# A change to a kernel

A Trainium2 kernel in raw Bass. Each change is traced through the code before it is run; then its result is given, and at the end why.

## The inputs

From the reference program:

~~~python
D_MODEL = 1024
BATCH = 1
SEQ = 512
DEPTH = 2
DEC_BATCH = 8
DEC_SEQ = 8
PAST_LEN = 4096
PAGE_SIZE = 128
N_MIXERS = 2
N_A_LAYERS = (DEPTH + 1) // 2
N_B_LAYERS = DEPTH // 2
CHUNK = 128
A_HEADS = 4
A_WIDTH = 3 * D_MODEL
A_HEAD_DIM = A_WIDTH // A_HEADS
CONV_WIDTH = 3
B_WIDTH = D_MODEL
N_GROUPS = 4
EXPERTS_PER_GROUP = 4
N_EXPERTS = N_GROUPS * EXPERTS_PER_GROUP
TOP_K_INNER = 2
D_EXPERT = D_MODEL // 4
PLE_DIM = 256
LN_EPS = 1e-5
DEEPNORM_ALPHA = (2 * DEPTH) ** 0.25
DEEPNORM_BETA = (8 * DEPTH) ** -0.25
kernel_name = "hybrid_chunkgmlp_shortconv_hmoe_step"
_drawn_inputs = setup_inputs
def setup_inputs(seed: int = 0) -> dict:
    key = jax.random.key(seed)
    ks = jax.random.split(key, 32)
    f32 = jnp.float32
    def nrm(k, shape, scale):
        return jax.random.normal(k, shape, f32) * scale
    return {
        "x_prompt": nrm(ks[0], (BATCH, SEQ, D_MODEL), 1.0),
        "x_sample": nrm(ks[1], (DEC_BATCH, DEC_SEQ, D_MODEL), 1.0),
        "state_conv": nrm(ks[2], (N_B_LAYERS, DEC_BATCH, CONV_WIDTH - 1, B_WIDTH), 1.0),
        "p_prompt": nrm(ks[3], (DEPTH, BATCH, SEQ, PLE_DIM), 1.0),
        "p_sample": nrm(ks[4], (DEPTH, DEC_BATCH, DEC_SEQ, PLE_DIM), 1.0),
        "a_w_in": nrm(ks[5], (N_A_LAYERS, D_MODEL, 2 * A_WIDTH), D_MODEL ** -0.5),
        "a_b_in": nrm(ks[6], (N_A_LAYERS, 2 * A_WIDTH), 0.02),
        "a_ln_g": 1.0 + nrm(ks[7], (N_A_LAYERS, A_WIDTH), 0.05),
        "a_ln_b": nrm(ks[8], (N_A_LAYERS, A_WIDTH), 0.02),
        "a_w_s": nrm(ks[9], (N_A_LAYERS, A_HEADS, CHUNK, CHUNK), 0.5 * CHUNK ** -0.5),
        "a_b_s": 1.0 + nrm(ks[10], (N_A_LAYERS, A_HEADS, CHUNK), 0.1),
        "a_w_out": nrm(ks[11], (N_A_LAYERS, A_WIDTH, D_MODEL), DEEPNORM_BETA * A_WIDTH ** -0.5),
        "b_w_in": nrm(ks[12], (N_B_LAYERS, D_MODEL, 3 * B_WIDTH), D_MODEL ** -0.5),
        "b_conv_w": nrm(ks[13], (N_B_LAYERS, CONV_WIDTH, B_WIDTH), CONV_WIDTH ** -0.5),
        "b_w_out": nrm(ks[14], (N_B_LAYERS, B_WIDTH, D_MODEL), DEEPNORM_BETA * B_WIDTH ** -0.5),
        "ln1_g": 1.0 + nrm(ks[15], (DEPTH, D_MODEL), 0.05),
        "ln1_b": nrm(ks[16], (DEPTH, D_MODEL), 0.02),
        "ln2_g": 1.0 + nrm(ks[17], (DEPTH, D_MODEL), 0.05),
        "ln2_b": nrm(ks[18], (DEPTH, D_MODEL), 0.02),
        "moe_w_group": nrm(ks[19], (DEPTH, D_MODEL, N_GROUPS), D_MODEL ** -0.5),
        "moe_b_group": nrm(ks[20], (DEPTH, N_GROUPS), 0.01),
        "moe_w_expert": nrm(ks[21], (DEPTH, D_MODEL, N_EXPERTS), D_MODEL ** -0.5),
        "moe_b_expert": nrm(ks[22], (DEPTH, N_EXPERTS), 0.01),
        "moe_w_gate_up": nrm(ks[23], (DEPTH, N_EXPERTS, D_MODEL, 2 * D_EXPERT), D_MODEL ** -0.5),
        "moe_w_down": nrm(ks[24], (DEPTH, N_EXPERTS, D_EXPERT, D_MODEL), DEEPNORM_BETA * D_EXPERT ** -0.5),
        "ple_w_gate": nrm(ks[25], (DEPTH, D_MODEL, D_MODEL), D_MODEL ** -0.5),
        "ple_b_gate": nrm(ks[26], (DEPTH, D_MODEL), 0.02),
        "ple_w_proj": nrm(ks[27], (DEPTH, PLE_DIM, D_MODEL), DEEPNORM_BETA * PLE_DIM ** -0.5),
    }
def setup_inputs(seed=0):
    import zlib
    import numpy as np
    out = dict(_drawn_inputs(seed))
    spreads = {}
    factors = {'a_ln_b': 2.884, 'moe_b_group': 24.546, 'moe_b_expert': 20.254, 'ple_b_gate': 8.0}
    for name, (base, spread) in spreads.items():
        noise = np.random.default_rng([zlib.crc32(name.encode()), seed]).standard_normal(out[name].shape)
        drawn = base * np.exp(spread * noise) if base else spread * noise
        out[name] = __import__('jax').numpy.asarray(drawn.astype(out[name].dtype))
    for name, factor in factors.items():
        out[name] = (out[name] * factor).astype(out[name].dtype)
    return out
~~~

## The kernel

This version passes the check below. Parts that the changes do not touch are left out, as marked.

~~~python
import concourse.bass as bass
from concourse import mybir
from contextlib import ExitStack
P = 128
D = 1024
KT = D // P
TP, TS = 512, 64
T = TP + TS
NT = 5
HALF = T // 2
AW = 3072
NH = 4
NE = 16
F = 256
PLE = 256
# ... lines 16 to 47 left out
class Chain:
    def __init__(self, eng, sem):
        self.eng, self.sem, self.base, self.k, self.it, self.per = eng, sem, 0, 0, 0, 0
# ... lines 51 to 55 left out
    def link(self, ins):
        self.k += 1
        ins.then_inc(self.sem, 1)
        self.eng.wait_ge(self.sem, self.base + self.k + (self.it * self.per if self.per else 0))
def trunk(nc, x_in, outs):
# ... lines 61 to 99 left out
    ident = new("ident", [P, P])
    below = new("below", [P, P])
    ones = new("ones", [P, P])
# ... lines 103 to 117 left out
    wtop = new("top_weights", [P, 2, NT])
# ... lines 119 to 122 left out
    xtok = at("x_tok", [P, NT, D], f32, S0)
# ... lines 124 to 153 left out
    p_tok = xh("p_tok", [P, NT, PLE], f32, 8192)
# ... lines 155 to 179 left out
    m16 = rtile(NT, NE)
# ... lines 181 to 186 left out
    mpre = rtile(NT + 1, NE)
# ... lines 188 to 201 left out
    def yrows(i, n, k):
        return yg3[0:n, k, :] if i % 4 == 3 else yg[0:n, i % 4, k, :]
    ctx = ExitStack()
    with ctx:
        ps = ctx.enter_context(nc.psum_tensor("ps", [P, 8, 512], f32))
        def sem(name):
            return ctx.enter_context(nc.semaphore(name))
        wld = [sem(f"w_loaded{j}") for j in range(4)]
        x_ld, small_ld, ws_ld, bv_ld = sem("x_loaded"), sem("small_loaded"), sem("ws_loaded"), sem("v_bias_loaded")
        blk_ld, bsl_ld = sem("blocks_loaded"), sem("bias_low_loaded")
        vc_ld, ln_ld, p_ld, wr_ld, past_ld = sem("v_cols_loaded"), sem("ln_loaded"), sem("p_loaded"), sem("router_loaded"), sem("past_loaded")
        xg_ld = [sem("x_gathered0"), sem("x_gathered1")]
        yg_ld = [sem(f"y_gathered{j}") for j in range(4)]
        ov_ld, ovx_ld = [sem("ovf_w0"), sem("ovf_w1")], [sem("ovf_x0"), sem("ovf_x1")]
        hi_done, split_done = sem("w_hi_done"), sem("w_split_done")
        eu_used = sem("expert_unit_used")
        mt_done = sem("pair_done")
        const_ok, cols_ok, ws_t, ws_cp, ws_ok = sem("consts_ready"), sem("cols_ready"), sem("ws_turned"), sem("ws_copied"), sem("ws_ready")
        bs_ok, bsh_ok, bsl_ok, ones_ok = sem("bias_spread"), sem("bias_high"), sem("bias_low"), sem("ones_ready")
        tr_done, tr_free = sem("turned"), sem("turned_free")
        xT_ok, xhi_ok, xlo_ok = sem("xT_ready"), sem("xhi_ready"), sem("xlo_ready")
        vps_done, vz_done, vg_done, vs_done, v_st = sem("v_product"), sem("v_biased"), sem("v_gelu"), sem("v_stats_done"), [sem("v_stored0"), sem("v_stored1")]
        vn_ok, vstate_st, sg_done, gm_done = sem("v_normed"), sem("v_state_stored"), sem("gate_product"), sem("g_done")
        u_done, gh_done, gl_done = sem("u_done"), sem("g_hi_done"), sem("g_lo_done")
        o_done = sem("out_added")
        pp_done = sem("ple_proj_copied")
        st_ok, sq_ok, rs_ok, nz_ok, ng_ok, nb_ok = sem("stats_ready"), sem("std_ready"), sem("rstd_ready"), sem("normed"), sem("norm_scaled"), sem("norm_done")
        x_st = sem("x_stored")
# ... lines 230 to 236 stand in the diff
        ov = [{n: sem(f"ovf_{n}{l}") for n in ("turned", "copied", "gu", "silu", "a", "aturned", "acopied", "y", "ycopied", "stored")} for l in range(DEPTH)]
        sg_ok, pe_ok = sem("gate_ready"), sem("layer_done")
        c_ok, cx_ok = sem("c_copied"), sem("cx_ready")
        past_t, past_ok, last_ok, last_t, last_cp, cs_st = sem("past_turned"), sem("past_ready"), sem("last_ready"), sem("last_turned"), sem("last_copied"), sem("conv_state_stored")
        out_cp, out_st = sem("rows_copied"), [sem("rows_stored0"), sem("rows_stored1")]
        dch, pch = sem("vector_chain"), sem("pool_chain")
        block = ctx.enter_context(nc.Block())
        def tok(i):
            return P if i < NT - 1 else TS
        def w8(w, j, k, c0, n=P):
            return w[:, j, k * 256 + c0:k * 256 + c0 + n]
        def w4(w, j, k, c0, n=P):
            return w[:, j, k * 512 + c0:k * 512 + c0 + n]
        def xk(x, k, c0, n):
            return x[:, k * T + c0:k * T + c0 + n]
        def pair(par):
            return ps[:, 2 * par:2 * par + 2, 0:HALF]
# ... lines 254 to 289 left out
        def _(sp):
# ... lines 291 to 300 left out
            sp.dma_start(xtok[:, 0:4, :], x_prompt).then_inc(x_ld, 16)
            sp.dma_start(xtok[0:TS, 4, :], x_sample).then_inc(x_ld, 16)
# ... lines 303 to 363 left out
            for i in range(NT):
                sp.wait_ge(out_cp, i + 1)
                dst = y_prompt[:, i, :] if i < 4 else y_sample
                sp.dma_start(dst, o_sb[0:tok(i), i % 2, :]).then_inc(out_st[i % 2], 16)
# ... lines 368 to 370 left out
        def _(pool):
# ... lines 372 to 380 left out
            ch.link(pool.memset(ident[:, :], 0.0))
            pool.memset(ones[:, :], 1.0)
            pool.memset(below[:, :], 1.0)
            pool.memset(eps[:, :], EPS)
            ch.link(pool.memset(xT[:, KT * T:], 0.0))
            ch.link(pool.memset(xtok[TS:P, 4, :], 0.0))
            ch.link(pool.memset(wss[:, :, :], 0.0))
            pool.affine_select(out=ident[:, :], in_=ident[:, :], compare_op=ALU.not_equal, fill=1.0, base=0,
                               pattern=[[-1, P]], channel_multiplier=1)
            pool.affine_select(out=below[:, :], in_=below[:, :], compare_op=ALU.is_gt, fill=0.0, base=0,
# ... lines 391 to 441 left out
            for l in range(DEPTH):
                pool.wait_ge(mt_done, M_P[l] - KT)
                ln_load(x_in["ln1_g"][l:l + 1, :], x_in["ln1_b"][l:l + 1, :])
                pool.dma_start(p_tok[:, 0:4, :], x_in["p_prompt"][l, 0].rearrange("(i p) d -> p i d", p=P)).then_inc(p_ld, 16)
                pool.dma_start(p_tok[0:TS, 4, :], x_in["p_sample"][l].rearrange("b s d -> (b s) d")).then_inc(p_ld, 16)
# ... lines 447 to 450 left out
                for i in range(NT):
                    pool.wait_ge(ng_ok, NT * l + i + 1)
                    pool.tensor_tensor(xtok[:, i, :], xtok[:, i, :], lnp[:, 1, :], ALU.add).then_inc(nb_ok, 1)
                    pool.wait_ge(nb_ok, NT * l + i + 1)
                    pool.dma_start(x_dram[l][P * i:P * i + tok(i), :], xtok[0:tok(i), i, :]).then_inc(x_st, 16)
# ... lines 456 to 463 left out
                    gather(s)
                n = pool.value_load(n_ovf[0:1, 0:1], min_val=0, max_val=OVF)
                with pool.If(n > 0):
                    o = ov[l]
                    pool.wait_ge(xtp, 2 * NE * (l + 1))
                    for i in range(OVF):
                        if i:
                            pool.wait_ge(o["turned"], i)
                        pool.indirect_dma_start(out=xg[:, 0, :], out_offset=None, in_=x_dram[l][:, :],
                                                in_offset=bass.IndirectOffsetOnAxis(ap=idx[:, NE + i:NE + i + 1], axis=0)).then_inc(ovx_ld[l], 16)
                    pool.wait_ge(o["stored"], 16 * OVF)
                pool.wait_ge(y_st, 16 * NE * (l + 1))
                pool.wait_ge(etl_ok, 2 * NE * (l + 1))
                pool.wait_ge(eu_used, EU * (l + 1))
                def norm2(rows):
                    for i in range(NT):
                        if i >= 4:
                            pool.wait_ge(st_ok, 2 * NT * l + NT + i - 3)
# ... lines 482 to 487 stand in the diff
                    norm2(NE * CAP)
                if l == 0:
                    pool.wait_ge(pe_ok, KT)
                    pool.dma_start(past[:, :], x_in["state_conv"][0].rearrange("b w d -> (b w) d")).then_inc(past_ld, 16)
                    pool.wait_ge(last_cp, 1)
                    pool.dma_start(conv_state_p, last_o[0:2, :]).then_inc(cs_st, 16)
                    pool.dma_start(conv_state_s, last_o[2:18, :]).then_inc(cs_st, 16)
                    pool.wait_ge(cs_st, 32)
        @block.scalar
        def _(act):
            def hi(d, it=0, step=0):
                j = d % 4
                n = 512 if U_P[0] <= d < U_E[0] or U_P[1] <= d < U_E[1] else UNIT
                assert step % 4 == 0
                act.wait_ge(wld[j], it * (4 * step) + loads_of_slot(d))
                wait_used(act, d, it, step)
                act.activation(whi[:, j, 0:n], raw[:, j, 0:n], ACT.Copy).then_inc(hi_done, 1)
            for i in range(NT):
                act.wait_ge(tr_done, TR_IN + i + 1)
                b = turned_bank(TR_IN + i)
                src = ps[:, b:b + 2, :].rearrange("p b (k t) -> p (b k) t", t=P)[:, :, 0:tok(i)]
                dst = xT[:, 0:KT * T].rearrange("p (k t) -> p k t", t=T)[:, :, P * i:P * i + tok(i)]
                act.activation(dst, src, ACT.Copy).then_inc(tr_free, 1)
                act.wait_ge(tr_free, TR_IN + i + 1)
                act.activation(xhi[:, 0:KT * T].rearrange("p (k t) -> p k t", t=T)[:, :, P * i:P * i + tok(i)], dst,
                               ACT.Copy).then_inc(xhi_ok, 1)
                if i == 1:
                    hi(0)
            act.activation(xhi[:, KT * T:], xT[:, KT * T:], ACT.Copy).then_inc(xhi_ok, 1)
# ... lines 517 to 519 left out
            act.activation(bsx[0:1, :, :], bss[:, :, :], ACT.Copy).then_inc(bsh_ok, 1)
            act.wait_ge(const_ok, 1)
            act.activation(ones_r[:, :], ones[:, :], ACT.Copy).then_inc(ones_ok, 1)
# ... lines 523 to 537 left out
            def a_round(r, it, step, split):
                for fl in range(ROUND):
# ... lines 540 to 547 left out
                    act.activation(ghi[:, fl, :], gf[:, fl % 2, :], ACT.Copy).then_inc(gh_done, 1)
                split(2)
                split(3)
            a_round(0, 0, 0, lambda j: hi(U_A + j + AHEAD))
            with act.Fori(0, AR - 2) as it:
                a_round(1, it, 1, lambda j: hi(U_A + 4 + j + AHEAD, it, 4))
            a_round(AR - 1, 0, 0, lambda j: hi(U_P[0] - 4 + j + AHEAD))
            def norm_tile(l, which, i):
                n = 2 * NT * l + NT * which + i
                act.wait_ge(st_ok, n + 1)
                act.activation(rstd[:, i:i + 1], mv[:, i, 1:2], ACT.Sqrt, bias=eps[:, 0:1]).then_inc(sq_ok, 1)
                act.wait_ge(rs_ok, 1 + n + 1)
                if which == 0:
                    b = turned_bank(TR_N1[l] + i)
                    dst, src = xtok[:, i, :].rearrange("p (b t) -> p b t", b=2), ps[:, b:b + 2, :]
                else:
                    dst, src = xtok[:, i, :], xtok[:, i, :]
                act.activation(dst, src, ACT.Identity, bias=nmr[:, i:i + 1], scale=rstd[:, i:i + 1]).then_inc(nz_ok, 1)
            for l in range(DEPTH):
                norm_tile(l, 0, 0)
                norm_tile(l, 0, 1)
# ... lines 569 to 575 stand in the diff
                    act.activation(halves(ppT[:, mo, :]), pair(mo % 2), ACT.Copy).then_inc(pp_done, 1)
                def router_rows(i):
                    act.wait_ge(r_turn, NT * l + i + 1)
                    if i >= 2:
                        act.wait_ge(r_mm, NT * l + i - 1)
                    act.activation(x1T[i % 2][:, :, :].rearrange("p (b k) t -> p b (k t)", b=2), ps[:, 2:4, :],
                                   ACT.Copy).then_inc(r_cp, 1)
                proj_out(0)
                proj_out(1)
                norm_tile(l, 0, 2)
                proj_out(2)
                proj_out(3)
                norm_tile(l, 0, 3)
                norm_tile(l, 0, 4)
                for i in range(NT):
                    router_rows(i)
                    if 1 <= i < 3:
                        hi(U_E[l] + i - 1)
# ... lines 594 to 601 left out
                def xT_hi(s, it=0, step=0):
                    q = it * (2 * step) + 2 * (NE * l + s)
                    for b in range(2):
                        act.wait_ge(xtp, q + (b + 1))
                        act.activation(eTh[:, 512 * b:512 * b + 512], ps[:, 2 + b, :], ACT.Copy).then_inc(eth_ok, 1)
                def y_out(s, it=0, step=0):
# ... lines 608 to 611 left out
                    act.activation(y_sb[:, :].rearrange("p (b t) -> p b t", b=2), ps[:, 4:6, :], ACT.Copy).then_inc(y_cp, 1)
# ... lines 613 to 617 left out
                def moe_step(s, it=0, step=0):
# ... lines 619 to 630 left out
                    if s < NE:
                        act.wait_ge(at_ok, q + 1)
                        act.activation(aTh[:, :], ps[:, 1, 0:F], ACT.Copy).then_inc(ath_ok, 1)
                act.wait_ge(x_st, 16 * NT * (l + 1))
                act.activation(xtok[:, :, :], xtok[:, :, :], ACT.Copy, scale=ALPHA).then_inc(xs_ok, 1)
# ... lines 636 to 645 left out
                with act.If(n > 0):
                    o = ov[l]
                    act.wait_ge(y_st, 16 * NE * (l + 1))
                    with act.Fori(0, OVF) as i:
                        act.wait_ge(o["turned"], i + 1)
                        act.activation(eTf[:, :].rearrange("p (b t) -> p b t", b=2), ps[:, 2:4, :], ACT.Copy).then_inc(o["copied"], 1)
                        act.wait_ge(o["gu"], i + 1)
                        act.activation(act_a[:, 0, :], ps[:, 0, 0:F], ACT.Silu).then_inc(o["silu"], 1)
                        act.wait_ge(o["aturned"], i + 1)
                        act.activation(aTf[:, :], ps[:, 1, 0:F], ACT.Copy).then_inc(o["acopied"], 1)
                        act.wait_ge(o["y"], i + 1)
                        act.activation(y_sb[:, :].rearrange("p (b t) -> p b t", b=2), ps[:, 4:6, :], ACT.Copy).then_inc(o["ycopied"], 1)
                        act.wait_ge(o["ycopied"], i + 1)
                        act.dma_start(y_dram[l][ds(i * P + NE * P, P), :], y_sb[:, :]).then_inc(o["stored"], 16)
                        act.wait_ge(o["stored"], i * 16 + 16)
                for j in range(AHEAD):
                    hi(U_G[l] + j)
                def n2_cols(i):
                    b = turned_bank(TR_N2[l] + i)
                    act.wait_ge(tr_done, TR_N2[l] + i + 1)
# ... lines 666 to 675 stand in the diff
                    for k in range(KT):
                        if wait_sem is xT_ok:
                            act.wait_ge(xT_ok, value + k)
                        act.activation(xk(xhi, k, 0, T), xk(xT, k, 0, T), ACT.Copy).then_inc(xhi_ok, 1)
                x_hi(xT_ok, KT * l + 1)
                for j in range(4):
                    if U_G[l] + j + AHEAD < U_END:
                        hi(U_G[l] + j + AHEAD)
                    for m in range(2):
                        mo = 2 * j + m
                        act.wait_ge(mt_done, M_G[l] + mo + 1)
                        if mo >= 2:
                            act.wait_ge(pe_ok, KT * l + mo - 1)
                        act.activation(halves(sgm[:, m, :]), pair(m), ACT.Sigmoid,
                                       bias=cols[:, C_BG + KT * l + mo:C_BG + KT * l + mo + 1]).then_inc(sg_ok, 1)
                if l == 0:
                    act.wait_ge(mt_done, M_G[0] + KT)
                    x_hi(pe_ok, KT)
                    for jj in range(4):
                        for m in range(2):
# ... lines 696 to 698 left out
                            act.activation(halves(c_sb[:, m, :]), pair(m), ACT.Copy).then_inc(c_ok, 1)
                        hi(U_CH + 2 * jj + AHEAD)
                        hi(U_CH + 2 * jj + 1 + AHEAD)
                    for r in range(BR):
                        for fl in range(ROUND):
                            q = ROUND * (AR + r) + fl
                            act.wait_ge(gm_done, q + 1)
                            act.activation(ghi[:, fl, :], gf[:, fl % 2, :], ACT.Copy).then_inc(gh_done, 1)
                            hi(U_B + 4 * r + fl + AHEAD)
                        if r == 0:
                            act.wait_ge(last_t, 1)
                            act.activation(last_o[:, :].rearrange("p (b t) -> p b t", b=2), ps[0:18, 6:8, :],
                                           ACT.Copy).then_inc(last_cp, 1)
            for i in range(NT):
# ... lines 713 to 716 left out
                act.activation(o_sb[:, i % 2, :].rearrange("p (b t) -> p b t", b=2), ps[:, b:b + 2, :],
                               ACT.Copy).then_inc(out_cp, 1)
        @block.vector
        def _(dve):
# ... lines 721 to 726 left out
            for i in range(NT):
                v = [x[:, 0:KT * T].rearrange("p (k t) -> p k t", t=T)[:, :, P * i:P * i + tok(i)] for x in (xlo, xT, xhi)]
# ... lines 729 to 751 left out
            def v_unit(n, j, it=0, step=0):
                if n >= 2 or step:
                    dve.wait_ge(v_st[j % 2], it * (16 * step) + (n // 2) * 32)
                for i in range(NT):
                    dve.wait_ge(vps_done, it * (NT * step) + (NT * n + i + 1))
                    dve.tensor_tensor(vst[:, j % 2, i, :], ps[:, (NT * n + i) % 4, 0:256],
                                      bvb[:, ds(it * (256 * step) + 256 * n, 256)], ALU.add).then_inc(vz_done, 1)
# ... lines 759 to 776 left out
            dve.tensor_scalar(rstd[:, :], mv[:, :, 1], EPS, None, ALU.add).then_inc(rs_ok, 1)
# ... lines 778 to 780 left out
            def v_norm(i):
                t = tok(i)
                ch.link(dve.tensor_scalar(vc[0:t, i, :], vc[0:t, i, :], rstd[0:t, i:i + 1], nmr[0:t, i:i + 1], ALU.mult, ALU.add))
                ch.link(dve.tensor_tensor(vc[0:t, i, :], vc[0:t, i, :], gb[0:t, 0, :], ALU.mult))
                dve.tensor_tensor(vc[0:t, i, :], vc[0:t, i, :], gb[0:t, 1, :], ALU.add).then_inc(vn_ok, 1)
# ... lines 786 to 798 left out
            def add_out(m0, o0, mo, it=0, step=0):
# ... lines 800 to 803 left out
                dve.tensor_tensor(x, x, pair(mo % 2), ALU.add).then_inc(o_done, 1)
# ... lines 805 to 832 left out
            def scale_of(i, n):
                dve.wait_ge(nz_ok, n)
                dve.tensor_tensor(xtok[:, i, :], xtok[:, i, :], lnp[:, 0, :], ALU.mult).then_inc(ng_ok, 1)
# ... lines 836 to 841 left out
                ch.link(dve.tensor_tensor(oh, minus4, s5[:, 7, :].unsqueeze(2).to_broadcast([P, NT, 4]), ALU.is_equal))
            for l in range(DEPTH):
                n1 = 2 * NT * l
                dve.wait_ge(ln_ld, 32 * (l + 1))
                if l:
                    dve.wait_ge(vs_done, NT * VU)
                def stats_of(i):
                    dve.wait_ge(tr_done, TR_N1[l] + i + 1)
                    b = turned_bank(TR_N1[l] + i)
                    for h in range(2):
                        ins = dve.bn_stats(vstat[:, i, h, :], ps[:, b + h, :])
                    ch.link(ins)
                    dve.bn_aggr(mv[:, i, :], vstat[:, i, 0:2, :].rearrange("p a b -> p (a b)")).then_inc(st_ok, 1)
                stats_of(0)
                stats_of(1)
                rstd_of(0, n1 + 1)
                rstd_of(1, n1 + 2)
                scale_of(0, n1 + 1)
# ... lines 860 to 866 stand in the diff
                    if i < NT:
                        stats_of(i)
                    if i > 2:
                        rstd_of(i - 1, n1 + i)
                    scale_of(i - 1, n1 + i)
                lo(U_E[l])
                lo(U_E[l] + 1)
                dve.wait_ge(wr_ld, 64 * (l + 1))
                dve.wait_ge(r_mm, NT * (l + 1))
                ch.link(dve.tensor_tensor(lg[:, :, :], ps[:, 0, 0:32 * NT].rearrange("p (t c) -> p t c", c=32)[:, :, 0:20],
                                          br[:, :].unsqueeze(1).to_broadcast([P, NT, 20]), ALU.add))
                minus4 = ovw[:, 5, 0:4].unsqueeze(1).to_broadcast([P, NT, 4])
                ch.link(dve.tensor_scalar(ovw[:, 5, 0:4], iota[:, 0:4], -4.0, None, ALU.add))
                dve.memset(m16[TS:P, 4, 0:1], 0.0).then_inc(m_ok, 1)
                gl = lg[:, :, 0:4]
                el = lg[:, :, 4:20].rearrange("p t (g j) -> p t g j", g=4)
                first_max(gl, ohg[:, :, :], 0)
                dve.tensor_tensor(r4[:, :, :], gl, s5[:, 0, :].unsqueeze(2).to_broadcast([P, NT, 4]), ALU.subtract).then_inc(r_ex, 1)
                ch.link(dve.tensor_tensor(t16[:, :, :, :], el, ohg[:, :, :].unsqueeze(3).to_broadcast([P, NT, 4, 4]), ALU.mult))
                ch.link(dve.tensor_reduce(out=ein[:, :, :], in_=t16.rearrange("p t g j -> p t j g"), op=ALU.add, axis=AX.X))
                first_max(ein[:, :, :], oh1[:, :, :], 1)
                ch.link(dve.scalar_tensor_tensor(out=ein[:, :, :], in0=oh1[:, :, :], scalar=-3.0e38, in1=ein[:, :, :], op0=ALU.mult, op1=ALU.add))
                first_max(ein[:, :, :], oh2[:, :, :], 2)
                dve.tensor_tensor(s5[:, 3, :], s5[:, 2, :], s5[:, 1, :], ALU.subtract).then_inc(r_ex, 1)
                for k, oh in enumerate((oh1, oh2)):
                    ins = dve.tensor_tensor(oh16[k], ohg[:, :, :].unsqueeze(3).to_broadcast([P, NT, 4, 4]),
                                            oh[:, :, :].unsqueeze(2).to_broadcast([P, NT, 4, 4]), ALU.mult)
                ch.link(ins)
                ch.link(dve.tensor_tensor(m16[:, :, :], oh16[0].rearrange("p t g j -> p t (g j)"), oh16[1].rearrange("p t g j -> p t (g j)"), ALU.add))
                ch.link(dve.memset(m16[TS:P, 4, :], 0.0))
                ch.link(dve.memset(mpre[:, 0, :], 0.0))
                for i in range(NT):
                    ins = dve.tensor_tensor(mpre[:, i + 1, :], mpre[:, i, :], m16[:, i, :], ALU.add)
                    if i < NT - 1:
                        ch.link(ins)
                ins.then_inc(m_ok, 1)
                dve.wait_ge(r_ex_ok, 2 * (l + 1))
                ch.link(dve.tensor_reduce(out=s5[:, 4, :], in_=r4[:, :, :], op=ALU.add, axis=AX.X))
                ch.link(dve.scalar_tensor_tensor(out=s5[:, 5, :], in0=s5[:, 3, :], scalar=1.0, in1=s5[:, 4, :], op0=ALU.add, op1=ALU.mult))
# ... lines 906 to 913 stand in the diff
                    ch.link(dve.scalar_tensor_tensor(out=ovw[:, 0, 8:24], in0=cnt, scalar=n, in1=ovw[:, 0, 8:24], op0=ALU.is_gt, op1=ALU.add))
                a = 0
                for step, b in ((1, 1), (2, 2), (4, 1), (8, 2)):
                    ch.link(dve.tensor_tensor(ovw[:, b, 8:24], ovw[:, a, 8:24], ovw[:, a, 8 - step:24 - step], ALU.add))
                    a = b
                incl = ovw[:, 2, 8:24]
                ch.link(dve.tensor_tensor(ovw[:, 3, 8:24], incl, ovw[:, 0, 8:24], ALU.subtract))
                ch.link(dve.tensor_scalar(ovw[:, 3, 8:24], ovw[:, 3, 8:24], 128.0, float(NE * CAP - CAP), ALU.mult, ALU.add))
                ch.link(dve.tensor_tensor(ovw[:, 3, 8:24], ovw[:, 3, 8:24], iota_e[:, :], ALU.subtract))
                ch.link(dve.tensor_scalar(post[:, :, :], rank, 128.0, None, ALU.is_ge))
                ch.link(dve.tensor_tensor(post[:, :, :], post[:, :, :], ovw[:, 3, 8:24].unsqueeze(1).to_broadcast([P, NT, NE]), ALU.mult))
                ch.link(dve.tensor_tensor(post[:, :, :], post[:, :, :], rank, ALU.add))
                ch.link(dve.tensor_tensor(post[:, :, :], post[:, :, :], iota_e[:, :].unsqueeze(1).to_broadcast([P, NT, NE]), ALU.add))
                for k in range(2):
                    ch.link(dve.tensor_tensor(t16.rearrange("p t g j -> p t (g j)"), oh16[k].rearrange("p t g j -> p t (g j)"), post[:, :, :], ALU.mult))
                    ch.link(dve.tensor_reduce(out=pmd[:, 0, NT * k:NT * k + NT], in_=t16.rearrange("p t g j -> p t (g j)"), op=ALU.add, axis=AX.X))
                dve.tensor_copy(pos_u[:, :, :].rearrange("p t k -> p k t"), pmd[:, 0, :].rearrange("p (k t) -> p k t", k=2)).then_inc(idx_ok, 1)
                ch.link(dve.tensor_copy(posi[:, 0, :], pmd[:, 0, :]))
# ... lines 932 to 942 left out
                ch.link(dve.tensor_reduce(out=ovw[0:1, 4, 0:OVF], in_=wide[0:1, :, :], op=ALU.add, axis=AX.X))
# ... lines 944 to 973 left out
                moe_step(0)
                moe_step(1)
                with dve.Fori(0, 3) as it:
                    for s in range(2, 6):
                        moe_step(s, it, 4)
                for s in range(NE - 2, NE + 1):
                    moe_step(s)
                n = dve.value_load(n_ovf[0:1, 0:1], min_val=0, max_val=OVF)
                with dve.If(n > 0):
                    o = ov[l]
                    with dve.Fori(0, OVF) as i:
                        dve.wait_ge(o["silu"], i + 1)
                        dve.tensor_tensor(act_a[:, 1, :], act_a[:, 0, :], ps[:, 0, F:2 * F], ALU.mult).then_inc(o["a"], 1)
                for j in range(AHEAD):
                    lo(U_G[l] + j)
                n2 = n1 + NT
                dve.wait_ge(xs_ok, l + 1)
                for i in range(NT + 1):
# ... lines 992 to 998 stand in the diff
                            ins = dve.bn_stats(vstat[:, i, h, :], xtok[:, i, 512 * h:512 * h + 512])
                        ch.link(ins)
                        dve.bn_aggr(mv[:, i, :], vstat[:, i, 0:2, :].rearrange("p a b -> p (a b)")).then_inc(st_ok, 1)
                    if i >= 1:
                        rstd_of(i - 1, n2 + i)
                dve.wait_ge(tr_free, TF_N2[l] + NT)
                for k in range(KT):
                    x, c = xk(xT, k, 0, T), KT * l + k
                    dve.tensor_scalar(x, x, cols[:, C_G2 + c:C_G2 + c + 1], cols[:, C_B2 + c:C_B2 + c + 1], ALU.mult, ALU.add).then_inc(xT_ok, 1)
                def x_lo(n):
                    for k in range(KT):
                        dve.wait_ge(xhi_ok, n + k + 1)
                        dve.tensor_tensor(xk(xlo, k, 0, T), xk(xT, k, 0, T), xk(xhi, k, 0, T).bitcast(f32), ALU.subtract).then_inc(xlo_ok, 1)
                x_lo(NT + 1 + 2 * KT * l)
                for j in range(4):
                    if U_G[l] + j + AHEAD < U_END:
                        lo(U_G[l] + j + AHEAD)
                    for m in range(2):
# ... lines 1017 to 1019 left out
                        dve.tensor_tensor(xk(xT, mo, 0, T), xk(xT, mo, 0, T), sgm[:, m, :], ALU.add).then_inc(pe_ok, 1)
                if l == 0:
# ... lines 1022 to 1029 left out
                    def conv_tile(f, m):
# ... lines 1031 to 1041 left out
                        for n in (1, 2):
                            dve.scalar_tensor_tensor(out=o_p, in0=cx[:, m, n:n + TP], scalar=w[n], in1=o_p, op0=ALU.mult, op1=ALU.add)
                            ch.link(dve.scalar_tensor_tensor(out=o_s, in0=own[:, :, n:n + SB], scalar=w[n], in1=o_s, op0=ALU.mult, op1=ALU.add))
# ... lines 1045 to 1066 left out
        def _(pe):
            def turn_rows(n, src):
                b = turned_bank(n)
                for k in range(KT):
                    ins = pe.transpose(ps[:, b + k // 4, (k % 4) * P:(k % 4) * P + P], src[:, k * P:k * P + P], ident[:, :])
                ins.then_inc(tr_done, 1)
            def turn_cols(n, i):
                b = turned_bank(n)
                for k in range(KT):
                    ins = pe.transpose(ps[:, b + k // 4, (k % 4) * P:(k % 4) * P + P], xk(xT, k, P * i, P), ident[:, :])
# ... lines 1077 to 1102 left out
            def input_turn(i):
                if i >= 2:
                    pe.wait_ge(tr_free, i - 1)
                turn_rows(TR_IN + i, xtok[:, i, :])
# ... lines 1107 to 1110 left out
            pe.transpose(ps[:, 0, 0:NCOL], colsrc[:, :], ident[0:NCOL, 0:NCOL])
            for h in range(NH):
                ins = pe.transpose(ps[:, 1, h * P:h * P + P], wsrc[:, h, :], ident[:, :])
# ... lines 1114 to 1182 left out
                    dense_tile(mo, 2, P * mo, ROUND, w4, ghi, glo, gview, ROUND - 1, ROUND).then_inc(mt_done, 1)
                for mo in range(2, KT):
                    if mo == 4:
                        pe.wait_ge(split_done, d + 2)
                    pe.wait_ge(o_done, o0 + (mo - 1))
                    dense_tile(mo % 2, 2 + mo // 4, P * (mo % 4), ROUND, w4, ghi, glo, gview).then_inc(mt_done, 1)
            a_round(0, 0, 0)
            with pe.Fori(0, AR - 1) as it:
                a_round(1, it, 1)
            for l in range(DEPTH):
                o_all = KT * (AR + BR * l)
                pe.wait_ge(o_done, o_all)
                def n1_turn(i):
                    if i >= 2:
                        pe.wait_ge(nz_ok, 2 * NT * l + i - 1)
                    turn_cols(TR_N1[l] + i, i)
                n1_turn(0)
# ... lines 1200 to 1209 stand in the diff
                def proj(mo):
                    if mo % 2 == 0:
                        pe.wait_ge(split_done, U_P[l] + mo // 2 + 1)
                    if mo >= 2:
                        pe.wait_ge(pp_done, KT * l + mo - 1)
                    dense_tile(mo % 2, mo // 2, P * (mo % 2), 2, w8, pThi, pTlo, pview).then_inc(mt_done, 1)
                def router_turn(i):
                    if i:
                        pe.wait_ge(r_cp, NT * l + i)
                    else:
                        pe.wait_ge(pp_done, KT * l + 4)
                        pe.wait_ge(wr_ld, 64 * (l + 1))
                    pe.wait_ge(nb_ok, NT * l + i + 1)
                    for k in range(KT):
                        ins = pe.transpose(ps[:, 2 + k // 4, (k % 4) * P:(k % 4) * P + P], xtok[:, i, k * P:k * P + P], ident[:, :])
                    ins.then_inc(r_turn, 1)
                def logits(i):
                    pe.wait_ge(r_cp, NT * l + i + 1)
                    for k in range(KT):
                        ins = pe.matmul(ps[:, 0, 32 * i:32 * i + 20], x1T[i % 2][:, k, :], wr[:, k, :], start=(k == 0), stop=(k == KT - 1))
                    ins.then_inc(r_mm, 1)
                n1_turn(2)
                n1_turn(3)
                pe.wait_ge(pl_ok, NT * (l + 1))
                proj(0)
                proj(1)
                proj(2)
                proj(3)
                n1_turn(4)
                router_turn(0)
                for i in range(1, NT):
                    router_turn(i)
# ... lines 1242 to 1254 stand in the diff
                    ins.then_inc(ab_used, 1)
                def turn_slots(s, it=0, step=0, par=0):
                    pe.wait_ge(xg_ld[par], it * (8 * step) + 16 * ((NE // 2) * l + s // 2 + 1))
                    if l or s or step:
                        pe.wait_ge(etl_ok, it * (2 * step) + 2 * (NE * l + s))
                    for k in range(KT):
                        ins = pe.transpose(ps[:, 2 + k // 4, (k % 4) * P:(k % 4) * P + P], xg[:, par, k * P:k * P + P], ident[:, :])
                        if k % 4 == 3:
                            ins.then_inc(xtp, 1)
                def gate_up(s, it=0, step=0):
                    q = it * step + (NE * l + s)
                    pe.wait_ge(etl_ok, q * 2 + 2)
                    if l or s or step:
                        pe.wait_ge(a_ok, q)
                    for a in range(2):
                        e = gu_unit(s) + a
                        pe.wait_ge(split_done, it * (3 * step) + (U_E[l] + e + 1))
# ... lines 1272 to 1290 left out
                            pe.matmul(out, th, wh, start=(a == 0), stop=False)
                            pe.matmul(out, th, wl, start=False, stop=False)
                            ins = pe.matmul(out, tl, wh, start=False, stop=(a == 1))
                    ins.then_inc(eu_used, 1)
                def turn_act(s, it=0, step=0):
                    q = it * step + (NE * l + s)
                    pe.wait_ge(a_ok, q + 1)
                    if l or s or step:
                        pe.wait_ge(atl_ok, q)
                    for c in range(2):
                        ins = pe.transpose(ps[:, 1, P * c:P * c + P], act_a[:, 1, P * c:P * c + P], ident[:, :])
                    ins.then_inc(at_ok, 1)
                def moe_step(s, it=0, step=0):
                    if s < NE:
                        gate_up(s, it, step)
                    if s < NE - 1:
                        turn_slots(s + 1, it, step, (s + 1) % 2)
                    if s >= 1 or step:
# ... lines 1309 to 1314 stand in the diff
                moe_step(1)
                with pe.Fori(0, 3) as it:
                    for s in range(2, 6):
                        moe_step(s, it, 4)
                for s in range(NE - 2, NE + 1):
                    moe_step(s)
                n = pe.value_load(n_ovf[0:1, 0:1], min_val=0, max_val=OVF)
                with pe.If(n > 0):
                    o = ov[l]
                    wgu = raw[:, 0:2, :].rearrange("p a (k c) -> p (a k) c", c=2 * F)
                    wdn = raw[:, 2, :].rearrange("p (k c) -> p k c", c=D)
                    pe.wait_ge(y_cp, NE * (l + 1))
                    with pe.Fori(0, OVF) as i:
                        pe.wait_ge(ovx_ld[l], i * 16 + 16)
                        for k in range(KT):
                            ins = pe.transpose(ps[:, 2 + k // 4, (k % 4) * P:(k % 4) * P + P], xg[:, 0, k * P:k * P + P], ident[:, :])
                        ins.then_inc(o["turned"], 1)
                        pe.wait_ge(o["copied"], i + 1)
# ... lines 1333 to 1337 left out
                        for c in range(2):
                            ins = pe.transpose(ps[:, 1, P * c:P * c + P], act_a[:, 1, P * c:P * c + P], ident[:, :])
# ... lines 1340 to 1348 left out
                for i in range(NT):
# ... lines 1350 to 1352 left out
                    turn_rows(TR_N2[l] + i, xtok[:, i, :])
# ... lines 1354 to 1363 left out
                if l == 0:
                    pe.wait_ge(past_ld, 16)
                    for k in range(KT):
                        ins = pe.transpose(ps[:, 6, 2 * RB * k:2 * RB * k + 2 * RB], past[:, k * P:k * P + P], ident[0:2 * RB, 0:2 * RB])
# ... lines 1368 to 1382 left out
                    for r in range(BR):
# ... lines 1384 to 1394 left out
                        if r == 0:
                            pe.wait_ge(last_ok, KT)
                            for k in range(KT):
                                ins = pe.transpose(ps[0:18, 6 + k // 4, (k % 4) * P:(k % 4) * P + P], last[:, k, :], ident[:, :])
# ... lines 1399 to 1413 left out
    arrays, ins, outs = {}, {}, []
# ... lines 1415 to 1417 left out
        ins[name] = nc.dram_tensor(f"in_{name}", a.shape, _mybir.dt.from_np(a.dtype), kind="ExternalInput").ap()
# ... lines 1419 to 1423 left out
~~~

## The check

Each version is built for the chip and then run in the instruction-level simulator with its race detector on. The run must end, and the outputs must be finite and agree with the reference within bounds. A version can fail by a data race, a semaphore race, a deadlock, NaN or inf, wrong values, a read of memory that it has not written, or a refusal by the build. The simulator fills memory that was never written with NaN and refuses most reads of bytes that still belong to an earlier tile. The race detector takes semaphore waits and drains, with what follows from them, as order. Queue order serves between TensorE's matmuls and transposes, except in the row-tile case below; on another engine it does not order a compute instruction's write after an earlier compute instruction's read, whatever the distance. It also counts as data races, when nothing orders them, two engines on one PSUM bank and 32-partition quadrant, reads included; two matmuls from different row tiles of one tiling mode into one bank and quadrant; and two Pool instructions in which different Q7 cores both read or both write the same 16 partitions, the cores being counted from each operand's start partition. A wait on an engine's compute instruction covers its earlier compute instructions. Most reads of SBUF or PSUM bytes last written under another tensor's name are refused, padding included.

## Change 1, to the kernel above

~~~diff
--- before.py
+++ after.py
@@ -230,7 +230,7 @@
         p_turn, ph_ok, pl_ok = sem("p_turned"), sem("pT_hi_ready"), sem("pT_lo_ready")
         r_turn, r_cp, r_mm = sem("router_turned"), sem("router_copied"), sem("router_product")
         r_ex, r_ex_ok, m_ok, rank_ok, ab_ok, ab_used, idx_ok = sem("exp_asked"), sem("exp_ready"), sem("onehot_ready"), sem("rank_ready"), sem("slot_onehot_ready"), sem("slot_onehot_used"), sem("idx_ready")
-        xs_ok = sem("x_scaled")
+        xs_ok, ym_ok, cb_ok = sem("x_scaled"), sem("first_rows_weighted"), sem("first_rows_added")
         xtp, eth_ok, etl_ok = sem("xg_turned"), sem("xgT_hi_ready"), sem("xgT_lo_ready")
         si_ok, a_ok, at_ok, ath_ok, atl_ok = sem("silu_done"), sem("a_ready"), sem("a_turned"), sem("aT_hi_ready"), sem("aT_lo_ready")
         y_cp, y_st = sem("y_copied"), sem("y_stored")
@@ -482,6 +482,11 @@
                         for k in range(2):
                             pool.indirect_dma_start(out=yrows(i, tok(i), k), out_offset=None, in_=y_dram[l][0:rows, :],
                                                     in_offset=bass.IndirectOffsetOnAxis(ap=pos_u[0:tok(i), i, k:k + 1], axis=0)).then_inc(yg_ld[i % 4], 16)
+                    pool.wait_ge(xs_ok, l + 1)
+                    for i in range(2, NT):
+                        t = tok(i)
+                        pool.wait_ge(ym_ok, 3 * l + i - 1)
+                        pool.tensor_tensor(xtok[0:t, i, :], xtok[0:t, i, :], yrows(i, t, 0), ALU.add).then_inc(cb_ok, 1)
                 with pool.If(n > 0):
                     norm2(SLOT_TILES * CAP)
                 with pool.If(n < 1):
@@ -569,7 +574,7 @@
                 for i in range(NT):
                     act.wait_ge(p_turn, NT * l + i + 1)
                     act.activation(pThi[:, :, P * i:P * i + tok(i)],
-                                   ps[:, i % 4, 0:2 * P].rearrange("p (k t) -> p k t", t=P)[:, :, 0:tok(i)], ACT.Copy).then_inc(ph_ok, 1)
+                                   ps[:, i % 4, 2 * P * (i // 4):2 * P * (i // 4) + 2 * P].rearrange("p (k t) -> p k t", t=P)[:, :, 0:tok(i)], ACT.Copy).then_inc(ph_ok, 1)
                 hi(U_P[l] + AHEAD)
                 def proj_out(mo):
                     act.wait_ge(mt_done, M_P[l] + mo + 1)
@@ -666,10 +671,17 @@
                     src = ps[:, b:b + 2, :].rearrange("p b (k t) -> p (b k) t", t=P)[:, :, 0:tok(i)]
                     act.activation(xT[:, 0:KT * T].rearrange("p (k t) -> p k t", t=T)[:, :, P * i:P * i + tok(i)], src,
                                    ACT.Copy).then_inc(tr_free, 1)
+                def weigh(i):
+                    act.wait_ge(yg_ld[i % 4], 32 * ((2 if i % 4 == 0 else 1) * l + i // 4 + 1))
+                    y = yrows(i, tok(i), 0)
+                    act.activation(y, y, ACT.Copy, scale=wtop[0:tok(i), 0, i:i + 1]).then_inc(ym_ok, 1)
+                weigh(2)
                 for i in range(NT):
                     norm_tile(l, 1, i)
                     if i:
                         n2_cols(i - 1)
+                    if i < 2:
+                        weigh(i + 3)
                 n2_cols(NT - 1)
                 def x_hi(wait_sem, value):
                     act.wait_ge(wait_sem, value)
@@ -860,7 +872,7 @@
                 for i in range(NT):
                     dve.wait_ge(ph_ok, NT * l + i + 1)
                     dve.tensor_tensor(pTlo[:, :, P * i:P * i + tok(i)],
-                                      ps[:, i % 4, 0:2 * P].rearrange("p (k t) -> p k t", t=P)[:, :, 0:tok(i)],
+                                      ps[:, i % 4, 2 * P * (i // 4):2 * P * (i // 4) + 2 * P].rearrange("p (k t) -> p k t", t=P)[:, :, 0:tok(i)],
                                       pThi[:, :, P * i:P * i + tok(i)].bitcast(f32), ALU.subtract).then_inc(pl_ok, 1)
                 lo(U_P[l] + AHEAD)
                 for i in range(2, NT + 1):
@@ -906,8 +918,8 @@
                 ch.link(dve.reciprocal(wtop[:, 0, :], s5[:, 5, :]))
                 ch.link(dve.tensor_tensor(wtop[:, 1, :], wtop[:, 0, :], s5[:, 3, :], ALU.mult))
                 dve.wait_ge(rank_ok, l + 1)
-                rank = ps[:, 1, 0:NT * NE].rearrange("p (t e) -> p t e", e=NE)
-                cnt = ps[:, 1, NT * NE:(NT + 1) * NE]
+                rank = ps[:, 7, 0:NT * NE].rearrange("p (t e) -> p t e", e=NE)
+                cnt = ps[:, 7, NT * NE:(NT + 1) * NE]
                 ch.link(dve.memset(ovw[:, 0:4, 0:8], 0.0))
                 ch.link(dve.tensor_scalar(ovw[:, 0, 8:24], cnt, 128.0, None, ALU.is_gt))
                 for n in (256.0, 384.0, 512.0):
@@ -992,7 +1004,9 @@
                     if i < NT:
                         t = tok(i)
                         dve.wait_ge(yg_ld[i % 4], 32 * ((2 if i % 4 == 0 else 1) * l + i // 4 + 1))
-                        for k in range(2):
+                        if i >= 2:
+                            dve.wait_ge(cb_ok, 3 * l + i - 1)
+                        for k in range(0 if i < 2 else 1, 2):
                             ch.link(dve.scalar_tensor_tensor(out=xtok[0:t, i, :], in0=yrows(i, t, k), scalar=wtop[0:t, k, i:i + 1],
                                                              in1=xtok[0:t, i, :], op0=ALU.mult, op1=ALU.add))
                         for h in range(2):
@@ -1200,10 +1214,8 @@
                 n1_turn(1)
                 pe.wait_ge(p_ld, 32 * (l + 1))
                 for i in range(NT):
-                    if i == 4:
-                        pe.wait_ge(pl_ok, NT * l + 1)
                     for k in range(2):
-                        ins = pe.transpose(ps[:, i % 4, k * P:k * P + tok(i)], p_tok[0:tok(i), i, k * P:k * P + P], ident[0:tok(i), 0:tok(i)])
+                        ins = pe.transpose(ps[:, i % 4, 2 * P * (i // 4) + k * P:2 * P * (i // 4) + k * P + tok(i)], p_tok[0:tok(i), i, k * P:k * P + P], ident[0:tok(i), 0:tok(i)])
                     ins.then_inc(p_turn, 1)
                 def pview(p, k, h):
                     return p[:, k, HALF * h:HALF * h + HALF]
@@ -1242,13 +1254,13 @@
                     logits(i - 1)
                 logits(NT - 1)
                 pe.wait_ge(m_ok, 2 * l + 1)
-                for mo in range(4, 8):
+                for mo in range(4, 7):
                     proj(mo)
-                pe.wait_ge(pp_done, KT * (l + 1))
                 pe.wait_ge(m_ok, 2 * l + 2)
-                pe.matmul(ps[:, 1, 0:NE * NT], below[:, :], m16[:, :, :].rearrange("p t e -> p (t e)"), start=True, stop=False)
-                pe.matmul(ps[:, 1, 0:NE * NT], ones[:, :], mpre[:, 0:NT, :].rearrange("p t e -> p (t e)"), start=False, stop=True)
-                pe.matmul(ps[:, 1, NE * NT:NE * NT + NE], ones[:, :], mpre[:, NT, :], start=True, stop=True).then_inc(rank_ok, 1)
+                pe.matmul(ps[:, 7, 0:NE * NT], below[:, :], m16[:, :, :].rearrange("p t e -> p (t e)"), start=True, stop=False)
+                pe.matmul(ps[:, 7, 0:NE * NT], ones[:, :], mpre[:, 0:NT, :].rearrange("p t e -> p (t e)"), start=False, stop=True)
+                pe.matmul(ps[:, 7, NE * NT:NE * NT + NE], ones[:, :], mpre[:, NT, :], start=True, stop=True).then_inc(rank_ok, 1)
+                proj(7)
                 for n in range(2 * NT):
                     pe.wait_ge(ab_ok, 2 * NT * l + n + 1)
                     ins = pe.matmul(ps[:, 6, 0:SLOT_TILES], amat[:, n % 2, :], bmat[:, n % 2, :], start=(n == 0), stop=(n == 2 * NT - 1))
@@ -1309,6 +1321,7 @@
                         down(s - 1, it, step)
                     if s < NE:
                         turn_act(s, it, step)
+                pe.wait_ge(pp_done, KT * (l + 1))
                 pe.wait_ge(idx_ok, 3 * (l + 1))
                 turn_slots(0)
                 moe_step(0)
~~~

### Trace

1. The diff in order.
- Semaphores `ym_ok` and `cb_ok` are new.
- Pool `norm2` gains a loop over tiles 2 to 4. It adds `yrows(i, t, 0)` into `xtok`, waits on `xs_ok` and `ym_ok`, and increments `cb_ok`.
- The ACT read for `pThi` moves to bank `i % 4`, columns `256*(i//4)` onward.
- ACT gains `weigh(i)` for tiles 2, 3 and 4, in place on `yg`/`yg3`, scaled by `wtop`.
- The DVE read for `pTlo` takes the same column shift.
- DVE reads `rank` and `cnt` from bank 7 instead of bank 1.
- In DVE's second norm, tiles 2 to 4 skip k = 0 and wait on `cb_ok`.
- PE's p transposes take the column shift, and the wait `pl_ok >= NT*l + 1` before i = 4 is gone.
- PE runs `proj(7)` after the rank products, which now go to bank 7. The `pp_done` wait moves down to just before `turn_slots(0)`.

2. Pool loop, possible deadlock at l = 0. `norm2` gathers tiles 0 to 3, then waits `st_ok` for 2NT*0 + 5 + 4 - 3 = 6 before tile 4. DVE produces that value from `bn_aggr` of second-norm tile 0. Does tile 0 need `cb_ok`? The guard `if i >= 2` says no, so the gathers finish. Pool then waits `ym_ok` for 1, 2 and 3. ACT issues `weigh(2)` before its norm loop, on `yg_ld[2]` reaching 32. It issues `weigh(3)` after tile 0, on `yg_ld[3]` reaching 32, and `weigh(4)` after tile 1, on `yg_ld[0]` reaching 32*(0+1+1) = 64. DVE reaches tile 1's stats without `cb_ok`, so ACT's norm of tile 1 can run. At l = 1 the `ym_ok` waits are 4, 5 and 6, against three increments per layer, and `yg_ld[0]` is awaited at 32*(2+1+1) = 128, matching two tiles per layer in that slot. There is no cycle.

3. Operands and arithmetic of that loop. Pool reads and writes SBUF only, and both inputs and the output start at partition 0, so each Q7 core keeps to its own 16 partitions. ACT multiplies y0 by `wtop[.., 0, ..]`, Pool adds it to the scaled `xtok`, and DVE adds the k = 1 term. The sum is the same apart from rounding. Pool's wait on `xs_ok` orders it after ACT's scaling, while DVE's wait on `cb_ok` orders its write after Pool's. Tile 4 has t = 64 and rows 0 to 63 throughout. The `wtop` values precede `idx_ok` on DVE. Pool's gathers need the positions produced after them, although the exact index wait is in omitted lines. These accesses raise no printed objection.

4. The p transposes, bank arithmetic. For i = 0 the two transposes write `ps[:, 0, 0:128]` and `ps[:, 0, 128:256]`. For i = 1, 2 and 3 the banks are 1, 2 and 3. For i = 4, i % 4 = 0 and i // 4 = 1, so the writes are `ps[:, 0, 256:320]` and `ps[:, 0, 384:448]`. The byte ranges are disjoint from tile 0's and stay inside the 512 columns. Readers use columns 256:512 with `[:, :, 0:tok(i)]`, giving 256:320 and 384:448, so values and written bytes match.

5. Does anything order PE's tile 4 write after the reads of tile 0? The readers are ACT, with `act.wait_ge(p_turn, NT * l + i + 1)`, and DVE, with `dve.wait_ge(ph_ok, NT * l + i + 1)`. At l = 0, ACT may read bank 0, columns 0:256, once `p_turn` is 1. PE increments `p_turn` to 1 after tile 0 and goes on through tiles 1, 2, 3 and 4. The only nearby PE wait is `p_ld` at 32, before tile 0. The deleted `pl_ok` wait at 1 was what placed tile 4 after both ACT's and DVE's read of tile 0. PE's next `pl_ok` wait, at `NT * (l + 1)`, comes after `n1_turn(2)` and `n1_turn(3)`, too late.

6. Do disjoint columns save it? Both accesses span partitions 0 to 127, hence all four quadrants of bank 0. The Trainium skill's PSUM page states that two engines in one bank and quadrant collide even at disjoint columns, and that the guard has to be by bank and quadrant. The check counts exactly this as a data race. The pair is PE's transpose for i = 4 and ACT's Copy for i = 0, with no semaphore path from ACT's read back to PE. DVE's subtract for i = 0 is unordered with the same write.

7. A second pair follows from the missing wait. ACT's read of tile 4 in bank 0 needs only `p_turn` at 5, while DVE's read of tile 0 in bank 0 needs `ph_ok` at 1. ACT does not wait on `pl_ok`, so two engines may read bank 0 together, and reads against reads count too. The same holds at l = 1 with 6 and 10.

8. The rank move. Is bank 7 free? Tiles turned for the first norm were read before `nz_ok`, and `router_turn(4)` waits `nb_ok` at NT*l + 5, which follows `ng_ok` and so `nz_ok` of tile 4. The reads are therefore over. The first rank matmul has start True, the second accumulates, and the third uses fresh columns 80:96 with start True after the group ended, so clearing bits costs nothing. DVE reads after `rank_ok`, and the slot products use bank 6.

9. `proj(7)` after the rank products. PE waits `m_ok` at 2, which DVE reaches from `r_mm` without needing `r_ex_ok` or `rank_ok`, so delaying `proj(7)` does not block it. ACT's later drain of pair 1 meets its `mt_done` once PE passes. ACT's order between that drain and the exponential is in omitted lines, yet the second `m_ok` increment needs neither. `pp_done` at 8 is still awaited before `turn_slots(0)` overwrites banks 2 and 3.

10. Weighing. The weighted sum, the rank move and the moved `proj(7)` hold up on the printed lines. The removed `pl_ok` wait leaves bank 0 written by PE for tile 4 while ACT and DVE may still read tile 0. No schedule supplies the missing order, and it arises in layer 0, before the other changed parts run. The forecast is a data race in the form of a PSUM bank conflict.

Verdict before the run: it fails with a data race (chance of passing: 4 in 100).

### Result

The version failed with a data race.

~~~text
PsumBankConflict: PSUM bank conflict (core 0): Activation READ(ps) and the earlier PE WRITE(ps) both use PSUM bank 0, partitions 0-31, and nothing orders them: the earlier instruction is PE instruction #4055 and engine Activation is only synchronized with PE instructions through #4047.
Prior Instruction I-7188 :  PE Matmult out=[dt.float32@ps_set+384:[[4096, 128], [1, 64]]] in=[dt.float32@ident_55_set:[[128, 64], [1, 64]], dt.float32@p_tok_100_set+1152:[[1280, 64], [1, 128]]] start_tensor_calc=True stop_tensor_calc=True is_transpose=True tile_size=(64, 128) tile_position=(0, 0)  update:S[p_turned]++1
Current Instruction I-1762 : ACT Activation wait:S[p_turned]>=1 out=[dt.float32r@pT_hi_101_set:[[1152, 128], [576, 2], [1, 128]]] in=[dt.float32@ps_set:[[4096, 128], [1, 256]], 0, 1, 0] func=ActivationFunctionType.Copy  update:S[pT_hi_ready]++1
~~~

## Trying a fix

Steps 5 and 6 found this fault. The PE write at `ps_set+384` is the second transpose of p tile 4; the ACT `Copy` waiting `p_turned>=1` reads tile 0 in bank 0. The deleted `pl_ok` wait set it off. Its return also orders step 7's ACT and DVE reads, because ACT reads tile 4 only after that write.

~~~diff
--- before.py
+++ after.py
@@ -1215,4 +1215,6 @@
                 pe.wait_ge(p_ld, 32 * (l + 1))
                 for i in range(NT):
+                    if i == 4:
+                        pe.wait_ge(pl_ok, NT * l + 1)
                     for k in range(2):
                         ins = pe.transpose(ps[:, i % 4, 2 * P * (i // 4) + k * P:2 * P * (i // 4) + k * P + tok(i)], p_tok[0:tok(i), i, k * P:k * P + P], ident[0:tok(i), 0:tok(i)])
~~~

`pl_ok` at 1, or 6 in layer 1, follows DVE's tile 0 subtract, which follows ACT's copy through `ph_ok`. PE then writes tile 4 with both reads over. Neither read needs tile 4, so the wait cannot deadlock, and no count changes. The shifted columns, weighing, rank move and late `proj(7)` stay. The remaining risk is a hidden fault there, especially in left-out ACT and Pool lines, though the printed waits cover them. Chance of passing: 88 in 100.

The patched version passed the check.

The pass confirms that the restored wait removes the conflict and that the rest of the change meets the check; the patched version was not run on a chip. The patch cures the fault. It gives up one part of the change: PE again holds tile 4's transposes until DVE has read tile 0. The shifted columns stay but supply no order.

## Why change 1 failed

The deciding rule stands in the stated check and in the Trainium skill's PSUM page: two engines must be kept apart by bank and quadrant, not by address. Before the change, `pl_ok` followed DVE's read, and through `ph_ok` ACT's read.

A chip can be harmed. The PSUM page reports `PSUM_COLLISION` and status 1004 when two such streams overlap in time, with mostly wrong data for the colliding reads. This kernel was not run on a chip.

The trace in hindsight. The forecast before the first run was right. Steps 5 and 6 decided it and hold. Step 2 reaches a true conclusion by a false reason: ACT's norm of tile 1 also waits for `rs_ok`, and DVE issues `rstd_of(1, ...)` only after tile 2's combine, which waits for `cb_ok` at 1 in layer 0. There is still no cycle, because `weigh(2)` comes before ACT's norm loop and Pool can therefore give that first `cb_ok`. Step 7's second pair is closed in the patched version by the same wait; the message does not name it. The patched version keeps the Pool adds, `weigh`, the rank move to bank 7 and the later `proj(7)`, so the check accepts what steps 2, 3, 8 and 9 examined, including the doubts that steps 3 and 9 left to omitted lines.

To carry over. When a change gives a PSUM write fresh columns and drops the wait that guarded reuse, check whether the bank and quadrants are still those of another engine's pending read or write; new columns in the same bank do not replace the wait.
